# A change to a kernel

A Trainium2 kernel in raw Bass. Each change is traced through the code before it is run; then its result is given, and at the end why.

## The inputs

From the reference program:

~~~python
D_MODEL = 1024
BATCH = 1
SEQ = 256
DEPTH = 2
HEAD_DIM = 64
MOBA_HEADS = 8
MOBA_BLOCK = 256
MOBA_TOPK = 3
SB_HEADS = 8
MLA_HEADS = 8
MLA_Q_LORA = 256
MLA_KV_LORA = 128
MLA_NOPE = 64
MLA_ROPE = 32
MLA_V = 64
MLA_QK = MLA_NOPE + MLA_ROPE
ROPE_THETA = 500000.0
PARTIAL_ROT = HEAD_DIM // 4
Q_BLOCK = 128
D_FF = 2816
N_BRANCH = 3
BRANCH_W = 512
N_SUB = 3
EPS = 1e-6
MOBA_W = MOBA_HEADS * HEAD_DIM
SB_W = SB_HEADS * HEAD_DIM
SPLIT_1 = 3 * MOBA_W
SPLIT_2 = SPLIT_1 + 3 * SB_W
SPLIT_3 = SPLIT_2 + MLA_Q_LORA
SPLIT_4 = SPLIT_3 + MLA_KV_LORA
SPLIT_5 = SPLIT_4 + MLA_ROPE
N_IN = SPLIT_5 + N_BRANCH * D_MODEL
CHUNK = 64
N_MIXERS = 2
N_LAYERS_A = (DEPTH + 1) // 2
N_LAYERS_B = DEPTH // 2
A_HEADS = 8
A_HEAD_DIM = 64
A_V_DIM = 2 * A_HEAD_DIM
T5_BUCKETS = 32
T5_MAX_DIST = 1024
B_HEADS = 16
B_HEAD_DIM = D_MODEL // B_HEADS
LEFT_CHUNKS = 8
BAND = (LEFT_CHUNKS + 1) * CHUNK
MAX_REL = 256
N_EXPERTS = 16
N_GROUPS = 4
E_PER_GROUP = N_EXPERTS // N_GROUPS
TOPK_GROUPS = 1
def setup_inputs(seed=0):
    out = dict(first_inputs(seed))
    for name, value in second_inputs(seed + 1).items():
        if name != "x":
            out[name + "_2"] = value
    return out
def setup_inputs(seed=0):
    import zlib
    import numpy as np
    out = dict(_drawn_inputs(seed))
    spreads = {}
    factors = {'mla_q_norm': 3.23,
     'ada_b_2': 4.241,
     'norm_mix_g_2': 8.0,
     'norm_ffn_g_2': 3.979,
     't5_bias_2': 3.646,
     'a_q_gain_2': 8.0,
     'a_k_gain_2': 8.0,
     'a_lambda_2': 3.836,
     'a_subln_g_2': 8.0,
     'b_q_gain_2': 8.0,
     'b_k_gain_2': 8.0,
     'b_rel_bias_2': 8.0}
    for name, (base, spread) in spreads.items():
        noise = np.random.default_rng([zlib.crc32(name.encode()), seed]).standard_normal(out[name].shape)
        drawn = base * np.exp(spread * noise) if base else spread * noise
        out[name] = __import__('jax').numpy.asarray(drawn.astype(out[name].dtype))
    for name, factor in factors.items():
        out[name] = (out[name] * factor).astype(out[name].dtype)
    return out
~~~

## The kernel

This version passes the check below. Parts that the changes do not touch are left out, as marked.

~~~python
from contextlib import ExitStack
import math
import numpy as np
import concourse.bass as bass
from concourse import mybir
F32 = mybir.dt.float32
F32R = mybir.dt.float32r
ACT = mybir.ActivationFunctionType
ALU = mybir.AluOpType
AX = mybir.AxisListType.X
P = 128
S = 256
NT = S // P
D = 1024
KT = D // P
DEPTH = 2
FF = 2816
HD = 64
NH = 8
W_BR = NH * HD
QL, KVL, ROPE, NOPE = 256, 128, 32, 64
# ... lines 22 to 24 left out
EXP, EF = 16, 512
# ... lines 26 to 38 left out
PARTS = 3
HEAD_CHUNKS = 16
NVEC = DEPTH * 9 + DEPTH * 6
SLICES = 3
UC = 2 * SLICES
# ... lines 44 to 47 left out
NSUB = DEPTH * 3 + DEPTH * 2
FFN_BLOCKS = FF // BLK
MOE_BLOCKS = EXP * EF // BLK
PROJ_W = 6 * 512 + QL + KVL + ROPE
MQ, MK = 1536, 2304
BRANCHES = (2, 0, 1)
SLOT_HEADS = 3 * NH
# ... lines 55 to 66 left out
    blocks, of = [("J", 1)], []
# ... lines 68 to 77 left out
    at = {}
    def use(*what):
        at[what] = len(at)
# ... lines 81 to 96 left out
        self.which, self.slots, self.fills, self.late = which, slots, fills, late
        self.maps = 16 // slots
        self.turns = {s: [] for s in range(slots)}
        for s, name, half in ((q_turns, "qT", 1), (k_turns, "kT", 1), (y_turns, "yT", 0)):
# ... lines 101 to 115 left out
BAND = Heads("b", 16, {0: [(6, 0), (6, 1)], 1: [(7, 0), (7, 1)], 2: [(8, 0), (8, 1)], 3: [(9, 0), (9, 1)], 4: [(10, 0)],
                       5: [(10, 1)], 6: [(11, 0)], 7: [(11, 1)], 11: [(12, 0)], 12: [(12, 1)]}, 4, 6, 9, None)
# ... lines 118 to 156 left out
    at = dict.fromkeys(kinds, 0)
    plan = []
    for step in steps:
# ... lines 160 to 228 left out
def build(nc, wstream, ada_stream, c_in, xin, const_in, vec_in, bgate_in, lam_in, rbias_in, t5_in, rel_in, rw_in, out):
    plan = make_plan()
# ... lines 231 to 241 left out
    with ExitStack() as ctx:
        def sb(name, shape, dt=F32):
            return ctx.enter_context(nc.sbuf_tensor(name, shape, dt))
        def sem(name):
            return ctx.enter_context(nc.semaphore(name))
# ... lines 247 to 252 left out
        tok = sb("tok", [P, NT, D])
        hT_at = nc.sbuf_base
        hT_hi = sb("hT_hi", [P, KT, S], F32R)
        hT_lo = sb("hT_lo", [P, KT, S], F32R)
# ... lines 257 to 274 left out
        end_hi = yT_hi[:, 2:4, :].rearrange("p a s -> p (a s)")
        end_lo = yT_lo[:, 2:4, :].rearrange("p a s -> p (a s)")
        tf_at = nc.sbuf_base
        tf = sb("tf", [P, 2, 512])
# ... lines 279 to 290 left out
        both = pair[:].rearrange("p a t c -> p a (t c)")
# ... lines 292 to 294 left out
        mod = sb("mod", [P, NVEC, KT])
        pick = nc.alloc_sbuf_tensor_at("pick", [P, 2, NT, 4, SLOTS], F32R, offset=nc.sbuf_base)
        c_row = sb("c_row", [P, D])
        ss = sb("ss", [P, 64])
        rs = sb("rs", [P, 64])
# ... lines 300 to 307 left out
        rw_hi = sb("rw_hi", [P, KT * EXP], F32R)
        rw_lo = sb("rw_lo", [P, KT * EXP], F32R)
# ... lines 310 to 316 left out
        logit_exp = rt[0:EXP].rearrange("p a c -> p (a c)")
        acc = ctx.enter_context(nc.psum_tensor("acc", [P, 4, 512], F32))
        gu = ctx.enter_context(nc.psum_tensor("gu", [P, 2, 512], F32))
        tr = ctx.enter_context(nc.psum_tensor("tr", [P, 2, 512], F32))
# ... lines 321 to 326 left out
        pe_used = sem("pe_used")
        tr_full = sem("tr_full")
        tr_free = sem("tr_free")
        th_ready = sem("th_ready")
        tf_ready = sem("tf_ready")
        sg_ready = sem("sg_ready")
        hid_ready = sem("hid_ready")
        rs_req = sem("rs_req")
        rs_done = sem("rs_done")
        acc_read = sem("acc_read")
        hi_part = sem("hi_part")
        x_part = sem("x_part")
        src_ready = sem("src_ready")
# ... lines 340 to 345 stand in the diff
        p_ready = sem("p_ready")
# ... lines 347 to 366 left out
        dve_up = sem("dve_up")
# ... lines 368 to 371 left out
        slice_sum = sem("slice_sum")
        sq_ready = sem("sq_ready")
        ada_done = sem("ada_done")
# ... lines 375 to 392 left out
        gate_made = sem("gate_made")
# ... lines 394 to 412 left out
        split_norms = [k for k in range(1, NSUB) if k < 3 * DEPTH or (k - 3 * DEPTH) % 2 == 0]
# ... lines 414 to 418 left out
        def halves_done(k):
# ... lines 420 to 425 stand in the diff
# ... lines 426 to 567 left out
        def _(act):
# ... lines 569 to 573 left out
            def hi_half(n, h):
                if h == 0:
                    act.wait_ge(landed[slots[n][0]], 16 * (slots[n][1] + 1))
                    act.wait_ge(pe_used, n + 1)
                c = slice(h * D, (h + 1) * D)
                ins = act.activation(w_hi[:, n % PARTS, c], stage[:, n % STAGES, c], ACT.Copy)
                ins.then_inc(hi_ready if h else hi_part, 1)
# ... lines 581 to 597 left out
            def squares(b, srcs):
                for i, (src, width) in enumerate(srcs):
                    ins = act.activation(tok[:, i % 2, 0:width], src, ACT.Square, scale=width ** -0.5,
                                         accum_out=ss[:, i:i + 1])
                    if i < len(srcs) - 1:
                        own(ins)
                ins.then_inc(rs_req, 1)
            def mean_square(request, at, halves, parts=None, read=None, full=None):
                if request > 1:
                    act.wait_ge(rs_req, request - 1)
                for h in range(2):
                    if parts:
                        act.wait_ge(x_ready if h else x_part, parts)
                    if full:
                        act.wait_ge(half_done, full - 1 + h)
                    ins = act.activation(both[:, h, :], halves[h], ACT.Square, scale=D ** -0.5,
                                         accum_out=ss[:, at + 8 * h:at + 8 * h + 1])
                    if h == 0 and read is not None:
                        ins.then_inc(read, 1)
# ... lines 617 to 627 stand in the diff
                        act.wait_ge(tr_full, b["u"] + r + 1)
                        src = tr[:, (b["u"] + r) % 2, :]
                    else:
                        act.wait_ge(tf_ready, b["tf"] + r + 1)
# ... lines 632 to 634 left out
                    act.activation(d, src[:, 0:w], ACT.Copy).then_inc(th_ready, 1)
            def ffn(b, nb, k):
                peeled, turns = block_order(nb)
                n0, g0 = b["n"], b["hid"]
                if k == 2:
                    act.activation(rw_hi[:], rw[:], ACT.Copy).then_inc(rwhi_ready, 1)
                    act.wait_ge(lam_dot, 1)
                    act.activation(lam_s[:, 2:4], lam_s[:, 0:2], ACT.Exp).then_inc(lam_exp, 1)
                if k == 2:
                    act.dma_start(z_mix[:, 0, :], c_in[1].partition_broadcast(P)).then_inc(c_ld, 16)
                if k == 3:
                    act.wait_ge(c_ld, 32)
                    act.activation(z_mix[:, 1, :], z_mix[:, 0, :], ACT.Silu).then_inc(c_ready, 1)
                def silu(g, i=0):
                    act.wait_ge(pe_used, n_b(g) + 1 + PARTS + STAGES * i)
                    if not isinstance(i, int) or g >= 1:
                        act.wait_ge(hid_ready, g0 + g + 2 * i)
                    first = isinstance(i, int) and g == 0
                    src = acc[:, 0:NT, 0:BLK] if first else gu[:, :, 0:BLK]
                    act.activation(pair[:, 0], src, ACT.Silu).then_inc(sg_ready, 1)
                def n_b(g):
                    return n0 + 1 if g == 0 else n0 + 3 * g
                def turn_hi(g, u, i=0):
                    act.wait_ge(tr_full, u + 1 + 2 * i)
                    if not isinstance(i, int) or g >= 1:
                        act.wait_ge(pe_used, n0 + 3 * g + 1 + 1 + PARTS + STAGES * i)
                    act.activation(hid_hi, tr[:, u % 2, :], ACT.Copy).then_inc(th_ready, 1)
                def block_(g, i=0):
                    if not isinstance(i, int) or g > 1:
                        hi(n0 + 3 * g - 1, i)
                    silu(g - 1, i)
                    hi(n0 + 3 * g, i)
                    hi(n0 + 3 * g + 1, i)
                    turn_hi(g - 1, hidden_turn(b["u"], g - 1), i)
                for g in range(1, 1 + peeled):
                    block_(g)
                with act.Fori(0, turns) as i:
                    block_(1 + peeled, i)
                    block_(2 + peeled, i)
                hi(n0 + 3 * nb - 1)
                silu(nb - 1)
                act.wait_ge(tr_full, hidden_turn(b["u"], nb - 1) + 1)
                act.wait_ge(pe_used, n0 + 1 + PARTS)
                act.activation(end_hi, tr[:, hidden_turn(b["u"], nb - 1) % 2, :], ACT.Copy).then_inc(th_ready, 1)
                ahead(n0 + 3 * nb)
# ... lines 680 to 936 left out
            def mixer(b, l):
# ... lines 938 to 1048 left out
                sigmoid(FILL_BLOCK[SLOT_HEADS - 3])
# ... lines 1050 to 1060 stand in the diff
            for t in range(NT):
                by_root(plan[0][1], 0, t)
            hi(0)
            for at, (step, b) in enumerate(plan):
                kind = step[0]
                if kind == "norm":
                    k = step[1]
# ... lines 1068 to 1077 stand in the diff
                        mean_square(norm_request(b, k, 1), 1, row_halves(1), NT * (k - 1) + 2)
# ... lines 1079 to 1090 stand in the diff
                        high(1)
                        by_root(b, k, 1)
                    else:
                        high(0)
                        hi(1)
                        high(1)
                    high(2)
                    if chunks:
                        hi(b["n"] + 2)
                    high(3)
                elif kind == "ffn" and not step[3]:
                    ffn(b, step[2], step[1])
                elif kind == "ffn":
                    l = (step[1] - 3 * DEPTH) // 2
                    act.wait_ge(count_ready, l + 1)
                    most = act.value_load(fullest_i[0:1, 0:1], min_val=0, max_val=S)
                    with act.If(most <= SLOTS):
                        moe(b, l)
# ... lines 1109 to 1115 stand in the diff
                    mixer(b, step[1])
                elif kind == "backT":
                    take_hi(b, 4, hT_hi, True)
                elif kind == "out":
                    for c in range(2, 4):
                        hi(b["n"] + c)
# ... lines 1122 to 1128 stand in the diff
                        act.activation((h_hi, h_lo)[part][:, t, half * 512:(half + 1) * 512], h_banks[j % 6],
                                       ACT.Copy).then_inc(h_ready, 1)
        @block.vector
        def _(dve):
            ups = 0
            turn, per_turn = 0, 0
            def own(ins):
                nonlocal ups
                ups += 1
                ins.then_inc(dve_up, 1)
                dve.wait_ge(dve_up, ups + per_turn * turn)
# ... lines 1140 to 1151 left out
            def lo_half(n, h, parts):
                dve.wait_ge(hi_ready, n + 1) if h else dve.wait_ge(hi_part, parts)
                c = slice(h * D, (h + 1) * D)
                ins = dve.tensor_tensor(w_lo[:, n % PARTS, c], stage[:, n % STAGES, c],
                                        w_hi[:, n % PARTS, c].bitcast(F32), ALU.subtract)
                if h:
                    ins.then_inc(chunk_ready, 1)
            def flat(ap):
                return ap.rearrange("p a b -> p (a b)")
            def take_lo(b, rounds, dst_hi, dst_lo, cols=None, width=(512, 512, 512, 512)):
                def rest(r):
                    dve.wait_ge(th_ready, b["th"] + r + 1)
                    w = width[r]
                    src = tf[:, (b["tf"] + r) % 2, 0:w] if cols else tr[:, (b["u"] + r) % 2, 0:w]
                    dve.tensor_tensor(flat(dst_lo[:, 2 * r:2 * r + w // S, :]), src,
                                      flat(dst_hi[:, 2 * r:2 * r + w // S, :]).bitcast(F32),
                                      ALU.subtract).then_inc(tr_free, 1)
# ... lines 1169 to 1175 left out
                            ins = dve.tensor_scalar(tf[:, (b["tf"] + r) % 2, a * S:(a + 1) * S],
                                                    tr[:, (b["u"] + r) % 2, a * S:(a + 1) * S], c0, c1, ALU.mult, op1)
# ... lines 1178 to 1196 left out
            def ada_bias(at, width, i=0):
# ... lines 1198 to 1201 left out
                else:
                    dst, bias = mod_flat[:, bass.ds(at + 2 * UC * i, width)], vec[:, bass.ds(base + 2 * UC * i, width)]
# ... lines 1204 to 1223 left out
            def late_gate():
# ... lines 1225 to 1229 left out
                dve.nop().then_inc(gate_made, 1)
            def factors(k):
                scale, gate = mods[:, k, 1, :], mods[:, k, 2, :]
# ... lines 1233 to 1235 left out
                ins = dve.scalar_tensor_tensor(scale, scale, 1.0, gain("pre"), ALU.add, ALU.mult)
                if 0 < k < 6:
                    own(dve.scalar_tensor_tensor(gate, gate, 1.0, gain("post"), ALU.add, ALU.mult))
                    if k % 3 != 1:
                        own(dve.tensor_scalar(gate, gate, 0.5, None, ALU.mult))
                else:
                    own(ins)
                if k:
                    dve.nop().then_inc(gate_made, 1)
            def ffn(b, k, nb):
                peeled, turns = block_order(nb)
                n0, g0, th0 = b["n"], b["hid"], b["th"]
                sg, hid = pair[:, 0], pair[:, 1]
# ... lines 1249 to 1253 left out
                def turn_lo(g, i=0, to=(hid_hi, hid_lo)):
                    dve.wait_ge(th_ready, th0 + g + 1 + 2 * i)
# ... lines 1256 to 1639 left out
            def mixer(b, l):
# ... lines 1641 to 1810 left out
                for s_ in range(SLOT_HEADS, len(MIX_FILL)):
# ... lines 1812 to 1817 stand in the diff
                if t == 0:
                    dve.wait_ge(gate_in, 16 * (k + 1))
                for h in range(2):
                    c = slice(512 * h, 512 * h + 512)
                    if k < 6:
                        dve.wait_ge(rs_req, resid_request(b, t)) if h else dve.wait_ge(acc_read, NT * k + t + 1)
                    elif t == 0:
                        dve.wait_ge(half_done, halves_done(k))
                    elif k % 2:
                        dve.wait_ge(whole_done, (k - 3 * DEPTH) // 2 + 1)
                    else:
                        dve.wait_ge(pe_used, b["n"] + PARTS)
                    dve.tensor_tensor(gated[:, c], acc[:, 2 * t + h, :], tok[:, 0, c], ALU.mult).then_inc(dve_up, 1)
                ups += 2
                if k < 6:
                    dve.wait_ge(rs_done, resid_request(b, t))
                if after:
                    dve.wait_ge(rs_done, norm_request(after, k + 1, 0))
                for h in range(2):
                    c = slice(512 * h, 512 * h + 512)
                    dve.wait_ge(dve_up, ups - 1 + h)
# ... lines 1839 to 1843 left out
                    ins.then_inc(x_ready if h else x_part, 1)
            factors(0)
            for at, (step, b) in enumerate(plan):
                kind = step[0]
                if kind == "norm":
                    k = step[1]
                    def scaled(r):
# ... lines 1851 to 1866 stand in the diff
                        dve.wait_ge(chunk_ready, b["n"])
                        dve.wait_ge(rs_done, norm_request(b, k, 0))
                        next_low(b["n"], 1)
# ... lines 1870 to 1877 stand in the diff
                    if k == 0 or not chunks:
                        if k == 0:
                            lo(0)
                        rest(0)
                        scaled(1)
                        scaled(2)
                        rest(1)
# ... lines 1885 to 1890 stand in the diff
                        scaled(1)
                        dve.wait_ge(rs_done, norm_request(b, k, 1))
                        lo_half(b["n"] + 1, 1, 0)
                        rest(1)
# ... lines 1895 to 1975 left out
        def _(pe):
            def mm3(dst, l_hi, l_lo, r_hi, r_lo, start, stop, signal=None):
                ins = pe.matmul(dst, l_hi, r_hi, start=start, stop=False, skip_group_check=True)
                if signal is not None:
                    ins.then_inc(signal, 1)
                pe.matmul(dst, l_hi, r_lo, start=False, stop=False, skip_group_check=True)
# ... lines 1982 to 2014 stand in the diff
                                            w_hi[:, s, k * 512:k * 512 + width], start=False, stop=r % 2 == 1 and k == 3,
# ... lines 2016 to 2023 stand in the diff
                s = n % PARTS
# ... lines 2025 to 2031 left out
                if t:
                    ins.then_inc(pe_used, 1)
            def last_rows(n, t, lhs):
                s = n % PARTS
                for h in range(2):
                    for k in range(2):
# ... lines 2038 to 2045 stand in the diff
                for k in ks:
                    l_hi, l_lo = lhs(k, t)
                    for h in range(2):
                        c = slice(k * D + h * 512, k * D + (h + 1) * 512)
                        ins = mm3(acc[:, 2 * t + h, :], l_hi, l_lo, w_hi[:, s, c], w_lo[:, s, c], False, last and k == 1)
                return ins
# ... lines 2052 to 2080 left out
            def low_rows(n, lhs):
# ... lines 2082 to 2088 left out
                ins.then_inc(pe_used, 1)
            def turn(u, srcs, i=0, per=0, scaled=None):
                if scaled is None:
                    pe.wait_ge(tr_free, u + 1 + per * i)
                else:
                    pe.wait_ge(tf_ready, scaled)
                for j, src in enumerate(srcs):
# ... lines 2096 to 2102 stand in the diff
                    first = isinstance(i, int) and g == 0
# ... lines 2104 to 2114 left out
                def block_(g, i=0):
                    up(n0 + 3 * g - 1, 0, g, i)
                    turn_hidden(g - 1, i)
# ... lines 2118 to 2124 stand in the diff
                for g in range(1, 1 + peeled):
# ... lines 2126 to 2134 left out
                def of(hi_part, lo_part):
                    return lambda k, t: tuple(v[:, (2 * k + t) * P:(2 * k + t + 1) * P] for v in (hi_part, lo_part))
                prev, last = n0 + 3 * g + 1, n0 + 3 * g + 2
# ... lines 2138 to 2141 left out
                row_part(prev, 0, (1,), of(hid_hi, hid_lo), False)
                pe.wait_ge(tr_free, hidden_turn(b["u"], g) + 1 + 2)
# ... lines 2144 to 2150 stand in the diff
                def bank(what):
# ... lines 2152 to 2263 left out
            def moe_dense(b):
# ... lines 2265 to 2286 left out
                def down(p, i, last):
                    pe.wait_ge(tr_free, u0 + 4 * p + 3 + 1 + 2 + 4 * i)
                    for h in range(2):
# ... lines 2290 to 2292 left out
                        for e in range(2):
                            for t in range(NT):
# ... lines 2295 to 2299 left out
                                if last and h == 1 and e == 1 and t == 0:
                                    ins.then_inc(half_done, 1)
                    ins.then_inc(whole_done if last else chunk_ready, 1 if last else PER_PAIR)
# ... lines 2303 to 2308 left out
                pe.nop().then_inc(pe_used, 3 * MOE_BLOCKS)
                for p in range(PAIRS):
                    expert_pair(p, last=p == PAIRS - 1)
                pe.wait_ge(whole_done, moe_first.index(n0) + 1)
# ... lines 2313 to 2319 stand in the diff
                    return b["u"] + hd.tr_at[what]
                def copied(*what):
                    pe.wait_ge(tr_free, u_of(*what) + 1 + 2)
                def half(c, t, dst, k0, first, last, ks=range(4)):
# ... lines 2324 to 2326 left out
                    for k in ks:
                        cols = slice(k * 512, (k + 1) * 512)
# ... lines 2329 to 2331 left out
                def take_turn(name, half, r):
                    at = 512 * half + 2 * r * P + (1024 if name == "kT" else 0)
                    if name == "yT":
                        if hd.which == "a":
                            pe.wait_ge(src_ready, b["src"] + 5 + half)
# ... lines 2337 to 2376 left out
                def out(s_):
# ... lines 2378 to 2385 left out
                        pe.wait_ge(fill_out[1], f0 + 3)
# ... lines 2387 to 2393 stand in the diff
                columns(n0 + 4, lambda t: acc[:, t, :], 0, 4, True, False)
# ... lines 2395 to 2418 left out
                last = hd.slots - 1
                out(last)
                pe.wait_ge(o_free, b["ov"] + last)
# ... lines 2422 to 2424 left out
                half(13, 1, acc[:, 2, :], 0, True, False).then_inc(pe_used, 1)
# ... lines 2426 to 2428 left out
                half(14, 0, acc[:, 1, :], 4, False, True, range(2, 4)).then_inc(half_used, 1)
# ... lines 2430 to 2436 stand in the diff
                def copied(*what):
                    pe.wait_ge(tr_free, u_of(*what) + 1 + 2)
                def part(c, t, dst, k0, ks, first, last):
# ... lines 2440 to 2442 left out
                    for k in ks:
                        cols = slice(k * 512, (k + 1) * 512)
# ... lines 2445 to 2480 left out
                def out(s_):
# ... lines 2482 to 2488 left out
# ... lines 2489 to 2495 stand in the diff
                columns(n0 + 4, lambda t: acc[:, t, :], 0, 4, True, False)
# ... lines 2497 to 2555 left out
                part(13, 1, acc[:, 2, :], 0, range(2, 4), False, False).then_inc(pe_used, 1)
# ... lines 2557 to 2561 left out
                chunk_wait(n0 + 15)
# ... lines 2563 to 2569 stand in the diff
                    return b["u"] + MIX_TR[what]
                def copied(*what):
                    pe.wait_ge(tr_free, u_of(*what) + 1 + 2)
                def half(c, t, dst, k0, first, last, src=(hT_hi, hT_lo)):
# ... lines 2574 to 2576 left out
                    for k in range(4):
                        cols = slice(k * 512, (k + 1) * 512)
                        ins = mm3(dst, *(v[:, k0 + k, t * P:(t + 1) * P] for v in src), w_hi[:, n % PARTS, cols],
                                  w_lo[:, n % PARTS, cols], first and k == 0, last and k == 3)
                    ins.then_inc(pe_used if t else half_used, 1)
                def up_q(t, pair_):
                    n = n0 + 4
                    for o, w in ((0, 512), (512, 256)):
                        for k in range(2):
                            cols = slice(k * 768 + o, k * 768 + o + w)
                            ins = mm3(pair_[:, o // 512, 0:w], yT_hi[:, k, t * P:(t + 1) * P], yT_lo[:, k, t * P:(t + 1) * P],
                                      w_hi[:, n % PARTS, cols], w_lo[:, n % PARTS, cols], k == 0, k == 1)
                    ins.then_inc(pe_used if t else half_used, 1)
                def up_kv(t, pair_):
                    n = n0 + 5
                    for h in range(2):
                        cols = slice(h * 512, h * 512 + 512)
                        ins = mm3(pair_[:, h, :], yT_hi[:, 2, t * P:(t + 1) * P], yT_lo[:, 2, t * P:(t + 1) * P],
                                  w_hi[:, n % PARTS, cols], w_lo[:, n % PARTS, cols], True, True)
                    ins.then_inc(pe_used if t else half_used, 1)
                def m_turns(r0):
# ... lines 2598 to 2604 stand in the diff
                turn(u_of("cT", 1), [proj[:, t, c0 + QL:c0 + QL + P] for t in range(NT)])
# ... lines 2606 to 2725 left out
                last = SLOT_HEADS - 1
# ... lines 2727 to 2735 left out
            pe.nop().then_inc(pe_used, PARTS)
            pe.wait_ge(ld, 16 * N_LD)
# ... lines 2738 to 2747 stand in the diff
                    most = pe.value_load(fullest_i[0:1, 0:1], min_val=0, max_val=S)
                    with pe.If(most <= SLOTS):
                        moe(b, l)
                    with pe.Else():
                        moe_dense(b)
# ... lines 2753 to 2761 stand in the diff
                        turn(b["u"] + r, merged(r))
                    last_fill()
                elif kind == "out":
                    def of(c):
                        return lambda k, t: tuple(v[:, 2 * c + k, t * P:(t + 1) * P] for v in (hT_hi, hT_lo))
# ... lines 2767 to 2773 left out
                    rows(b["n"] + 1, of(1), False, False)
                    for t in range(NT):
                        for c in range(2, 4):
# ... lines 2777 to 2786 stand in the diff
                    pe.wait_ge(rw_ready, 1)
                    for t in range(NT):
                        for k in range(KT):
# ... lines 2790 to 2796 stand in the diff
                    for t in range(NT):
                        ins = pe.transpose(tr[:, b["u"] % 2, t * EXP:(t + 1) * EXP], logit_exp[:, t * P:(t + 1) * P],
                                           ident[0:EXP, 0:EXP])
# ... lines 2800 to 2852 left out
    at = 0
    def tiles(m, kt, width):
        return m.reshape(kt, P, width).transpose(1, 0, 2)
    def add(block, pitch=None):
        nonlocal at
        kt, width = block.shape[1], block.shape[2]
# ... lines 2859 to 2861 left out
    def ffn(blocks):
        held = None
        for g, u, d in blocks:
            for half in range(2):
                r = slice(512 * half, 512 * half + 512)
                add(np.concatenate([tiles(g[r], 4, BLK), tiles(u[r], 4, BLK)], 2))
            if held is not None:
                add(held)
            held = tiles(d, 2, D)
        add(held)
# ... lines 2872 to 2874 left out
    def col_blocks(m, width=512):
        for half in range(2):
# ... lines 2877 to 2880 left out
        def columns(c, part, width=512):
            add(tiles(w_in[512 * part:512 * part + 512, c:c + width], 4, width), 512)
        for part in range(2):
            columns(3072, part, PROJ_W - 3072)
        for part in range(2):
# ... lines 2886 to 2888 left out
        for part in range(2):
# ... lines 2890 to 2902 left out
    for l, which in enumerate("ab"):
# ... lines 2904 to 2928 left out
        cols = np.concatenate([np.asarray(p).reshape(-1, P).T for p in parts], 1)
# ... lines 2930 to 2936 left out
    for name, src in (("a_q", "a_q_gain_2"), ("a_k", "a_k_gain_2"), ("b_q", "b_q_gain_2"), ("b_k", "b_k_gain_2")):
# ... lines 2938 to 2960 left out
~~~

## The check

Each version is built for the chip and then run in the instruction-level simulator with its race detector on. The run must end, and the outputs must be finite and agree with the reference within bounds. A version can fail by a data race, a semaphore race, a deadlock, NaN or inf, wrong values, a read of memory that it has not written, or a refusal by the build. The simulator fills memory that was never written with NaN and refuses most reads of bytes that still belong to an earlier tile. The race detector takes semaphore waits and drains, with what follows from them, as order. Queue order serves between TensorE's matmuls and transposes, except in the row-tile case below; on another engine it does not order a compute instruction's write after an earlier compute instruction's read, whatever the distance. It also counts as data races, when nothing orders them, two engines on one PSUM bank and 32-partition quadrant, reads included; two matmuls from different row tiles of one tiling mode into one bank and quadrant; and two Pool instructions in which different Q7 cores both read or both write the same 16 partitions, the cores being counted from each operand's start partition. A wait on an engine's compute instruction covers its earlier compute instructions. Most reads of SBUF or PSUM bytes last written under another tensor's name are refused, padding included.

## Change 1, to the kernel above

~~~diff
--- before.py
+++ after.py
@@ -340,6 +340,11 @@
         x_ready = sem("x_ready")
         whole_done = sem("whole_done")
         half_done = sem("half_done")
+        last_half = sem("last_half")
+        row_read = sem("row_read")
+        turn_half = sem("turn_half")
+        pair_read = sem("pair_read")
+        hi_two = sem("hi_two")
         s_full = sem("s_full")
         s_free = sem("s_free")
         m_ready = sem("m_ready")
@@ -420,6 +425,8 @@
             return 2 * min(k + 1, 3 * DEPTH) + max(0, k + 1 - 3 * DEPTH)
         def norm_request(b, k, t):
             return b["req"] - NT + 2 * t + 2 if 1 <= k <= 6 else b["req"] + t + 1
+        def turned_pair(r):
+            return gu if r % 2 else tr
         def resid_request(b, t):
             return b["req"] + 2 * t + 1
         ident, ones, tri = cst("ident"), cst("ones"), cst("tri")
@@ -617,11 +624,16 @@
                 ins.then_inc(rs_req, 1)
             def row_halves(t):
                 return [x[:, t, 512 * h:512 * h + 512] for h in range(2)]
-            def gated_square(b, k, t):
-                if t:
-                    act.wait_ge(pe_used, b["n"] + PARTS)
-                mean_square(resid_request(b, t), NT + t, [acc[:, 2 * t + h, :] for h in range(2)], read=acc_read,
-                            full=None if t else halves_done(k))
+            def gated_square(b, k):
+                mean_square(resid_request(b, 0), NT, [acc[:, h, :] for h in range(2)], read=acc_read, full=halves_done(k))
+            def second_square(b, k):
+                act.wait_ge(rs_req, resid_request(b, 1) - 1)
+                act.wait_ge(pe_used, b["n"] + PARTS)
+                act.activation(both[:, 1, :], acc[:, 3, :], ACT.Square, scale=D ** -0.5,
+                               accum_out=ss[:, NT + 9:NT + 10]).then_inc(acc_read, 1)
+                act.wait_ge(row_read, k + 1)
+                act.activation(both[:, 0, :], acc[:, 2, :], ACT.Square, scale=D ** -0.5,
+                               accum_out=ss[:, NT + 1:NT + 2]).then_inc(rs_req, 1)
             def take_hi(b, rounds, dst, plain, width=512):
                 for r in range(rounds):
                     if plain:
@@ -1050,11 +1062,13 @@
                 sigmoid(FILL_BLOCK[SLOT_HEADS - 1])
                 hi(n0 + MIX_CHUNKS)
                 hi(n0 + MIX_CHUNKS + 1)
+            def half_by_root(b, k, t, half):
+                act.wait_ge(rs_done, norm_request(b, k, t))
+                c = slice(512 * half, 512 * half + 512)
+                act.activation(tok[:, 1 - t, c], x[:, t, c], ACT.Copy, scale=rs[:, t:t + 1]).then_inc(src_ready, 1)
             def by_root(b, k, t):
-                act.wait_ge(rs_done, norm_request(b, k, t))
                 for half in range(2):
-                    c = slice(512 * half, 512 * half + 512)
-                    act.activation(tok[:, 1 - t, c], x[:, t, c], ACT.Copy, scale=rs[:, t:t + 1]).then_inc(src_ready, 1)
+                    half_by_root(b, k, t, half)
             act.wait_ge(ld, 16 * N_LD)
             for t in range(NT):
                 mean_square(norm_request(plan[0][1], 0, t), t, row_halves(t))
@@ -1068,10 +1082,14 @@
                     chunks = k < 3 * DEPTH or (k - 3 * DEPTH) % 2 == 0
                     def high(r):
                         t, half = r // 2, r % 2
-                        act.wait_ge(tf_ready, b["tf"] + r + 1)
-                        act.activation(hT_hi[:, 4 * half:4 * half + 4, t * P:(t + 1) * P],
-                                       tf[:, (b["tf"] + r) % 2, :].rearrange("p (c s) -> p c s", c=4),
-                                       ACT.Copy).then_inc(th_ready, 1)
+                        for two in range(2):
+                            act.wait_ge(pair_read if two else turn_half, 4 * k + r + 1)
+                            for j in range(2):
+                                c = 4 * half + 2 * two + j
+                                ins = act.activation(hT_hi[:, c, t * P:(t + 1) * P],
+                                                     turned_pair(r)[:, two, j * P:(j + 1) * P], ACT.Identity,
+                                                     scale=mod[:, 3 * k + 1, c:c + 1], bias=mod[:, 3 * k, c:c + 1])
+                            ins.then_inc(th_ready if two else hi_two, 1)
                     if k and not chunks:
                         mean_square(norm_request(b, k, 0), 0, row_halves(0), NT * (k - 1) + 1)
                         by_root(b, k, 0)
@@ -1079,12 +1097,21 @@
                         high(0)
                         by_root(b, k, 1)
                         high(1)
+                    elif k and k <= 6:
+                        mean_square(norm_request(b, k, 0), 0, row_halves(0), NT * (k - 1) + 1)
+                        hi_half(b["n"] + 1, 0)
+                        half_by_root(b, k, 0, 0)
+                        second_square(plan[at - 1][1], k - 1)
+                        high(0)
+                        half_by_root(b, k, 0, 1)
+                        hi_half(b["n"] + 1, 1)
+                        mean_square(norm_request(b, k, 1), 1, row_halves(1), NT * (k - 1) + 2)
+                        high(1)
+                        by_root(b, k, 1)
                     elif k:
                         mean_square(norm_request(b, k, 0), 0, row_halves(0), NT * (k - 1) + 1)
                         hi_half(b["n"] + 1, 0)
                         by_root(b, k, 0)
-                        if k <= 6:
-                            gated_square(plan[at - 1][1], k - 1, 1)
                         high(0)
                         hi_half(b["n"] + 1, 1)
                         mean_square(norm_request(b, k, 1), 1, row_halves(1), NT * (k - 1) + 2)
@@ -1109,7 +1136,7 @@
                     with act.Else():
                         moe_dense(b)
                 elif kind == "resid" and step[1] < 6:
-                    gated_square(b, step[1], 0)
+                    gated_square(b, step[1])
                 elif kind == "heads":
                     two_maps(b) if step[1] == "a" else heads(b, BAND)
                 elif kind == "mixer":
@@ -1122,7 +1149,7 @@
                     ahead(b["n"] + 4)
                 elif kind == "route":
                     act.wait_ge(logits_made, step[1] + 1)
-                    act.activation(logit_exp, gu[0:EXP, 1, 0:S], ACT.Exp, scale=-1.0).then_inc(th_ready, 1)
+                    act.activation(logit_exp, acc[0:EXP, 3, 0:S], ACT.Exp, scale=-1.0).then_inc(th_ready, 1)
                     for j in range(8):
                         act.wait_ge(h_full, 8 * step[1] + j + 1)
                         part, t, half = j // 4, j // 2 % 2, j % 2
@@ -1812,6 +1839,23 @@
                     for t in range(NT):
                         take_block(s_, t)
                     lo(n0 + MIX_CHUNKS + s_ - SLOT_HEADS)
+            def second_gated(k, b, h):
+                nonlocal ups
+                c = slice(512 * h, 512 * h + 512)
+                if h:
+                    dve.wait_ge(acc_read, NT * k + 2)
+                    ups += 1
+                else:
+                    dve.wait_ge(last_half, k + 1)
+                dve.tensor_tensor(tok[:, 0, c], acc[:, 2 + h, :], tok[:, 0, c],
+                                  ALU.mult).then_inc(dve_up if h else row_read, 1)
+            def second_sum(k, b):
+                dve.wait_ge(rs_done, resid_request(b, 1))
+                for h in range(2):
+                    c = slice(512 * h, 512 * h + 512)
+                    dve.wait_ge(dve_up, ups) if h else dve.wait_ge(row_read, k + 1)
+                    dve.scalar_tensor_tensor(x[:, 1, c], tok[:, 0, c], rs[:, NT + 1:NT + 2], x[:, 1, c],
+                                             ALU.mult, ALU.add).then_inc(x_ready if h else x_part, 1)
             def residual(k, b, t, after=None):
                 nonlocal ups
                 gated, row = tok[:, 1 - t, :], x[:, t, :]
@@ -1851,16 +1895,21 @@
                         dve.wait_ge(tr_full, b["u"] + r + 1)
                         if r >= 2:
                             dve.wait_ge(tr_free, b["u"] + r + 1)
-                        for j in range(4):
-                            c = 4 * (r % 2) + j
-                            ins = dve.tensor_scalar(tf[:, (b["tf"] + r) % 2, j * P:(j + 1) * P],
-                                                    tr[:, (b["u"] + r) % 2, j * P:(j + 1) * P],
-                                                    mod[:, 3 * k + 1, c:c + 1], mod[:, 3 * k, c:c + 1], ALU.mult, ALU.add)
-                        ins.then_inc(tf_ready, 1)
+                        for two in (1, 0):
+                            if two == 0:
+                                dve.wait_ge(hi_two, 4 * k + r + 1)
+                            for j in range(2):
+                                c, at = 4 * (r % 2) + 2 * two + j, (2 * two + j) * P
+                                ins = dve.tensor_scalar(tf[:, (b["tf"] + r) % 2, at:at + P],
+                                                        turned_pair(r)[:, two, j * P:(j + 1) * P],
+                                                        mod[:, 3 * k + 1, c:c + 1], mod[:, 3 * k, c:c + 1],
+                                                        ALU.mult, ALU.add)
+                            ins.then_inc(pair_read if two else tf_ready, 1)
                     def rest(r):
                         t, half = r // 2, r % 2
                         at = (slice(None), slice(4 * half, 4 * half + 4), slice(t * P, (t + 1) * P))
                         dve.wait_ge(th_ready, b["th"] + r + 1)
+                        dve.wait_ge(tf_ready, b["tf"] + r + 1)
                         dve.tensor_tensor(hT_lo[at], tf[:, (b["tf"] + r) % 2, :].rearrange("p (c s) -> p c s", c=4),
                                           hT_hi[at].bitcast(F32), ALU.subtract).then_inc(tr_free, 1)
                     if k == 3 * DEPTH + 2:
@@ -1870,8 +1919,10 @@
                         dve.wait_ge(next_lo, 2)
                         dve.nop().then_inc(chunk_ready, 1)
                     chunks = k < 3 * DEPTH or (k - 3 * DEPTH) % 2 == 0
-                    if k and chunks and k < 3 * DEPTH + 2:
+                    if k and chunks and k <= 6:
+                        second_gated(k - 1, plan[at - 1][1], 0)
                         lo_half(b["n"] + 1, 0, split_norms.index(k) + 1)
+                        second_gated(k - 1, plan[at - 1][1], 1)
                     scaled(0)
                     if k == 3 * DEPTH + 2:
                         lo_half(b["n"] + 1, 0, split_norms.index(k) + 1)
@@ -1885,6 +1936,14 @@
                         rest(2)
                         if k == 0:
                             lo(b["n"] + 1)
+                    elif k <= 6:
+                        rest(0)
+                        second_sum(k - 1, plan[at - 1][1])
+                        lo_half(b["n"] + 1, 1, 0)
+                        scaled(1)
+                        rest(1)
+                        scaled(2)
+                        rest(2)
                     else:
                         residual(k - 1, plan[at - 1][1], 1)
                         rest(0)
@@ -1982,33 +2041,45 @@
                 return pe.matmul(dst, l_lo, r_hi, start=False, stop=stop, skip_group_check=True)
             def chunk_wait(n, i=0, rounds=1):
                 pe.wait_ge(chunk_ready, n + 1 + STAGES * rounds * i)
-            def norm_round(u, tf0, r, src0):
+            def norm_round(b, r):
                 t, half = r // 2, r % 2
-                pe.wait_ge(src_ready, src0 + r + 1)
-                pe.wait_ge(tf_ready, tf0 + r - 1) if r >= 2 else pe.wait_ge(tr_free, u + r + 1)
+                pe.wait_ge(src_ready, b["src"] + r + 1)
+                if r >= 2:
+                    pe.wait_ge(tf_ready, b["tf"] + r - 1)
+                    pe.wait_ge(th_ready, b["th"] + r - 1)
+                elif r == 0:
+                    pe.wait_ge(tr_free, b["u"] + 2)
                 for j in range(4):
                     c = 4 * half + j
-                    ins = pe.transpose(tr[:, (u + r) % 2, j * P:(j + 1) * P], tok[:, 1 - t, c * P:(c + 1) * P], ident)
+                    ins = pe.transpose(turned_pair(r)[:, j // 2, j % 2 * P:(j % 2 + 1) * P],
+                                       tok[:, 1 - t, c * P:(c + 1) * P], ident)
+                    if j == 1:
+                        ins.then_inc(turn_half, 1)
                 ins.then_inc(tr_full, 1)
             def normed(b, part):
                 def ready(t):
                     if part == 0 and t == 1:
-                        norm_round(b["u"] - 4, b["tf"] - 4, 3, b["src"] - 4)
+                        norm_round(plan[0][1], 3)
                     pe.wait_ge(tr_free, b["u"] - 1 + part + 2 * t)
                 return ready
-            def first_columns(b, dst, width=512):
+            def first_columns(k_norm, norm, b, dst, width=512):
                 for t in range(NT):
                     for part in range(2):
                         r, n = 2 * t + part, b["n"] + part
                         s = n % PARTS
                         if t == 0:
                             chunk_wait(n)
-                        pe.wait_ge(th_ready, b["th"] - 3 + r)
                         for k in range(4):
+                            if k == 0:
+                                pe.wait_ge(hi_two, 4 * k_norm + r + 1)
+                            elif k == 2:
+                                pe.wait_ge(th_ready, b["th"] - 3 + r)
                             lhs = hT_hi[:, 4 * part + k, t * P:(t + 1) * P]
                             for w in (w_hi, w_lo):
                                 pe.matmul(dst(t), lhs, w[:, s, k * 512:k * 512 + width], start=r % 2 == 0 and k == 0 and w is w_hi,
                                           stop=False, skip_group_check=True)
+                        if r < 3:
+                            norm_round(norm, r + 1)
                         pe.wait_ge(tr_free, b["u"] - 1 + r)
                         for k in range(4):
                             ins = pe.matmul(dst(t), hT_lo[:, 4 * part + k, t * P:(t + 1) * P],
@@ -2016,8 +2087,6 @@
                                             skip_group_check=True)
                         if t:
                             ins.then_inc(pe_used, 1)
-                        if t == 0:
-                            norm_round(b["u"] - 4, b["tf"] - 4, 2 + part, b["src"] - 4)
             def columns(n, dst, k0, kts, first, last, width=512, src=(hT_hi, hT_lo), i=0, pitch=512, ready=None,
                         only=range(NT)):
                 chunk_wait(n, i)
@@ -2038,8 +2107,8 @@
                         l_hi, l_lo = lhs(k, t)
                         c = slice(k * D + h * 512, k * D + (h + 1) * 512)
                         ins = mm3(acc[:, 2 * t + h, :], l_hi, l_lo, w_hi[:, s, c], w_lo[:, s, c], False, k == 1)
-                    if t == 0:
-                        ins.then_inc(half_done, 1)
+                    if t == 0 or h == 0:
+                        ins.then_inc(last_half if t else half_done, 1)
                 return ins
             def row_part(n, t, ks, lhs, last):
                 s = n % PARTS
@@ -2096,7 +2165,7 @@
                     rows_ = src.shape[-1]
                     ins = pe.transpose(tr[0:rows_, u % 2, j * P:(j + 1) * P], src, ident)
                 ins.then_inc(tr_full, 1)
-            def ffn(b, nb, k=None):
+            def ffn(norm, b, nb, k):
                 peeled, turns = block_order(nb)
                 n0, g0 = b["n"], b["hid"]
                 def up(n, half, g, i=0, ready=None):
@@ -2118,7 +2187,7 @@
                     up(n0 + 3 * g, 1, g, i)
                     down(n0 + 3 * g + 1, g - 1, isinstance(i, int) and g == 1, False, i)
                 if k:
-                    first_columns(b, lambda t: acc[:, t, :])
+                    first_columns(k, norm, b, lambda t: acc[:, t, :])
                 else:
                     for half in range(2):
                         up(n0 + half, half, 0, ready=normed(b, half))
@@ -2144,7 +2213,7 @@
                 chunk_wait(last)
                 last_rows(last, 0, of(end_hi, end_lo))
                 row_part(prev, 1, (0, 1), of(hid_hi, hid_lo), False).then_inc(pe_used, 1)
-                row_part(last, 1, (0, 1), of(end_hi, end_lo), True).then_inc(pe_used, 1)
+                last_rows(last, 1, of(end_hi, end_lo)).then_inc(pe_used, 1)
             def moe(b, l):
                 n0 = b["n"]
                 u0 = b["u"]
@@ -2313,7 +2382,7 @@
                 pe.nop().then_inc(chunk_ready, PER_PAIR)
             def small_mm(dst, lhs, rhs, start=True, stop=True):
                 return pe.matmul(dst, lhs, rhs, start=start, stop=stop, skip_group_check=True)
-            def heads(b, hd):
+            def heads(norm, b, hd):
                 n0, f0, per = b["n"], b["fo"], hd.maps
                 width = HD * per
                 def u_of(*what):
@@ -2387,7 +2456,7 @@
                     small_mm(o[:, 0:width], pT[:, 0:128], proj[:, 0, at:at + width])
                     small_mm(o[:, P:P + width], pT[:, 128:256], proj[:, 0, at:at + width], True, False)
                     small_mm(o[:, P:P + width], pT[:, 256:384], proj[:, 1, at:at + width], False, True).then_inc(o_full, 1)
-                first_columns(b, lambda t: acc[:, t, :])
+                first_columns(3 * DEPTH + 2, norm, b, lambda t: acc[:, t, :])
                 for part in range(2):
                     columns(n0 + 2 + part, lambda t: acc[:, 2 + t, :], 4 * part, 4, part == 0, part == 1)
                 pe.wait_ge(pre_out, b["po"] + 1)
@@ -2430,7 +2499,7 @@
                 half(15, 0, acc[:, 0, :], 4, False, True).then_inc(half_done, 1)
                 half(14, 1, acc[:, 3, :], 4, False, True).then_inc(pe_used, 1)
                 half(15, 1, acc[:, 2, :], 4, False, True).then_inc(pe_used, 1)
-            def two_maps(b):
+            def two_maps(norm, b):
                 n0, f0 = b["n"], b["fo"]
                 def u_of(*what):
                     return b["u"] + MAP_TR[what]
@@ -2489,7 +2558,7 @@
                     small_mm(o[:, 0:P], pT[:, 0:128], proj[:, 0, at:at + P])
                     small_mm(o[:, P:2 * P], pT[:, 128:256], proj[:, 0, at:at + P], True, False)
                     small_mm(o[:, P:2 * P], pT[:, 256:384], proj[:, 1, at:at + P], False, True).then_inc(o_full, 1)
-                first_columns(b, lambda t: acc[:, t, :])
+                first_columns(3 * DEPTH, norm, b, lambda t: acc[:, t, :])
                 for c in range(2):
                     columns(n0 + 2 + c, lambda t: acc[:, 2 + t, :], 4 * c, 4, c == 0, c == 1)
                 pe.wait_ge(pre_out, b["po"] + 1)
@@ -2563,7 +2632,7 @@
                 part(15, 0, acc[:, 0, :], 4, range(2, 4), False, True).then_inc(half_done, 1)
                 part(14, 1, acc[:, 3, :], 4, range(2, 4), False, True).then_inc(pe_used, 1)
                 part(15, 1, acc[:, 2, :], 4, range(4), False, True).then_inc(pe_used, 1)
-            def mixer(b, l):
+            def mixer(norm, b, l):
                 n0, f0, o0 = b["n"], b["fo"], b["ov"]
                 c0 = 6 * 512
                 def u_of(*what):
@@ -2598,7 +2667,7 @@
                     for r in range(r0, r0 + 2):
                         at = (MQ if r < 4 else MK) + QK_C * 2 * (r % 4)
                         turn(u_of("mT", r), [proj[:, t, at + QK_C * j:at + QK_C * (j + 1)] for j in range(2) for t in range(NT)])
-                first_columns(b, lambda t: acc[:, t, 0:PROJ_W - c0], PROJ_W - c0)
+                first_columns(3 * l + 1, norm, b, lambda t: acc[:, t, 0:PROJ_W - c0], PROJ_W - c0)
                 columns(n0 + 2, lambda t: acc[:, 2 + t, :], 0, 4, True, False)
                 pe.wait_ge(src_ready, b["src"] + 1)
                 turn(u_of("cT", 0), [proj[:, t, c0 + k * P:c0 + (k + 1) * P] for k in range(2) for t in range(NT)])
@@ -2738,10 +2807,11 @@
             for step, b in plan:
                 kind = step[0]
                 if kind == "norm":
-                    for r in range(3 if step[1] == 0 else 2 if step[1] < 3 * DEPTH or (step[1] - 3 * DEPTH) % 2 == 0 else 4):
-                        norm_round(b["u"], b["tf"], r, b["src"])
+                    norm = b
+                    for r in range(3 if step[1] == 0 else 1 if step[1] in split_norms else 4):
+                        norm_round(norm, r)
                 elif kind == "ffn" and not step[3]:
-                    ffn(b, step[2], step[1])
+                    ffn(norm, b, step[2], step[1])
                 elif kind == "ffn":
                     l = (step[1] - 3 * DEPTH) // 2
                     pe.wait_ge(count_ready, l + 1)
@@ -2753,9 +2823,9 @@
                         pe.wait_ge(tr_full, b["u"] + MOE_BLOCKS)
                         pe.nop().then_inc(tr_full, MOE_TURNS - MOE_BLOCKS)
                 elif kind == "heads":
-                    two_maps(b) if step[1] == "a" else heads(b, BAND)
+                    two_maps(norm, b) if step[1] == "a" else heads(norm, b, BAND)
                 elif kind == "mixer":
-                    last_fill = mixer(b, step[1])
+                    last_fill = mixer(norm, b, step[1])
                 elif kind == "backT":
                     pe.wait_ge(mg_ready, b["mg"] - 2)
                     for r in range(2):
@@ -2777,10 +2847,10 @@
                             if t == 0:
                                 pe.wait_ge(tr_free, b["u"] + c - 1)
                                 chunk_wait(b["n"] + c)
-                            if t == 0 and c == 3:
-                                last_rows(b["n"] + c, t, of(c))
-                                continue
-                            ins = row_part(b["n"] + c, t, (0, 1), of(c), c == 3)
+                            if c == 3:
+                                ins = last_rows(b["n"] + c, t, of(c))
+                            else:
+                                ins = row_part(b["n"] + c, t, (0, 1), of(c), False)
                             if t:
                                 ins.then_inc(pe_used, 1)
                 elif kind == "route":
@@ -2790,7 +2860,7 @@
                             if k % 4 == 0:
                                 pe.wait_ge(tr_free, b["u"] - 4 + 2 * t + k // 4 + 1 + 2)
                             e, cols = slice(k * EXP, (k + 1) * EXP), slice(t * P, (t + 1) * P)
-                            ins = mm3(gu[0:EXP, 1, cols], rw_hi[:, e], rw_lo[:, e], hT_hi[:, k, cols], hT_lo[:, k, cols],
+                            ins = mm3(acc[0:EXP, 3, cols], rw_hi[:, e], rw_lo[:, e], hT_hi[:, k, cols], hT_lo[:, k, cols],
                                       k == 0, k == KT - 1)
                     ins.then_inc(logits_made, 1)
                     pe.wait_ge(th_ready, b["th"] + 1)
~~~

### Trace

1. The hunks in order.
- Semaphores `last_half`, `row_read`, `turn_half`, `pair_read` and `hi_two` are added.
- `turned_pair(r)` names both banks of `tr` (r even) or both of `gu` (r odd).
- ACT: `gated_square` keeps row 0. `second_square` reads acc bank 3, then bank 2, into `ss` columns 11 and 3.
- ACT: `by_root` is split by half. `high(r)` reads PSUM directly and takes `scale` and `bias` from `mod`. There is a new branch for 1 <= k <= 6.
- Route logits move from gu bank 1 to acc bank 3, for ACT's read and PE's write.
- DVE: `second_gated` and `second_sum` are added. `scaled` reads bank 1, then bank 0. `rest` gains a `tf_ready` wait. The k <= 6 order is new.
- PE: `norm_round` writes turned pairs. `first_columns` interleaves rounds 1 to 3. `last_rows` signals `last_half`. `ffn`, `heads`, `two_maps` and `mixer` take `norm`. Split norms issue only round 0.

2. Do the banks collide inside one round? Round 0 writes tr bank 0 (j=0,1, `turn_half`), then bank 1 (j=2,3, `tr_full`). ACT reads bank 0 after `turn_half`. DVE reads bank 1 after `tr_full` and increments `pair_read`. ACT takes bank 1 after that, and DVE takes bank 0 only after `dve.wait_ge(hi_two, 4 * k + r + 1)`. At every point the two engines hold different banks. Each of the three counters rises by one per round and four per norm, so 4k+r+1 matches for k=0 (1..4), k=5 (21..24) and k=9 (37..40).

3. Is a pair reused too early? Round 2 returns to `tr`; it waits `tf_ready` b.tf+1 (DVE done with round 0) and `th_ready` b.th+1 (ACT done). Round 3 waits for +2 of each on gu. Round 0 waits `tr_free` b.u+2, which covers both old tr turns. Round 1 has no gu wait of its own. Its `src_ready` follows `rs_done`, itself behind the residual row that consumed the previous sublayer, whose printed FFN case read gu before its down matmul. After round 3, `first_columns` at r=3 waits `tr_free` b.u+2 = norm.u+6, which is `rest(3)`.

4. Second residual row, k=1, resid request base R. PE's `last_rows(last, 1)` ends bank 2 with `last_half`, then bank 3 with `pe_used`. DVE multiplies bank 2 while ACT squares bank 3. ACT enters bank 2 after `row_read`, DVE enters bank 3 after `acc_read` = 2. Request order is R+1, R+2, R+3, R+4, and `second_square` increments `rs_req` only on its last instruction, so both `ss` columns 11 and 3 precede it. The scratch `both` is guarded by `rs_req` at R+2. The in-place write to `tok[:, 0]` follows row 0's reads through `dve_up`. `mixer`'s `out` also signals `last_half` once, so k+1 holds for k=0..5.

5. Does the new order deadlock for 1 <= k <= 6?
- ACT runs square 0, half-root, second square, `high(0)`, half-root, `hi_half`, square 1, `high(1)`.
- DVE runs gated 0, `lo_half`, gated 1, `scaled(0)`, `rest(0)`, `second_sum`, `lo_half`, `scaled(1)`.
- PE runs round 0, chunk n high products, round 1, low products, then chunk n+1, whose `lo_half` precedes `scaled(1)`.
- Round 2 needs `by_root(1)`, after `high(1)`, after `scaled(1)`'s `pair_read`.
Each wait points at something earlier on its producer's queue. For k=8, round 1 needs `by_root(0)` and chunk n0, both ahead of DVE's `scaled(1)`.

6. Route: acc bank 3 was last read by residual row 1. Round 2's `src_ready` follows that row's `x_ready`, so the logits come later. `pe.wait_ge(th_ready, b["th"] + 1)` keeps the PE work after it behind the Exp. The list `h_banks` is left out.

7. The new operands of `high`: `scale=mod[:, 3 * k + 1, c:c + 1], bias=mod[:, 3 * k, c:c + 1]`. Formerly only DVE read these bytes in the norm, and ACT read `tf` after `tf_ready`, which carried the DVE order. That wait is gone from `high`. As pointer operands they are legal: the Trainium skill's ScalarE page allows per-partition scale and bias. What orders them after DVE's writes to `mod`?

8. For k >= 1, ACT's `mean_square` waits `x_part`/`x_ready` from DVE's residual of k-1. If `factors(k)` lies before that residual on DVE, as `gate_made` suggests, the chain holds; its call lines are left out.

9. For k=0 there is no residual. DVE runs `factors(0)` directly before its plan loop, writing `mods[:, 0, 1, :]` through `scalar_tensor_tensor(scale, scale, 1.0, gain("pre"), ...)`. Its signal is `own(ins)`, on `dve_up`; the `gate_made` increment is under `if k:`. The next DVE instruction is `scaled(0)`, which begins with a wait on `tr_full`, and its first signal to ACT is `pair_read`.

10. ACT at k=0 waits `ld`, takes `mean_square` with no `parts`, then `by_root` on `rs_done`, then `hi(0)` on `landed` and `pe_used`, then `high(0)` with `two` = 0 on `turn_half` >= 1. That value comes from PE's round 0, which waits `src_ready` 1 (ACT) and `tr_free` 2. The initial `tr_free` credit's line is not printed, but no DVE increment stands between `factors(0)` and `scaled(0)`, so a DVE credit would come before `factors(0)`. The `rs_done` chain starts from ACT's own squares. PE's prologue is `pe_used` and `ld` alone.

11. So at k=0, r=0, two=0, ACT reads `mod[:, 1, 0:1]`, `mod[:, 1, 1:2]` and the shift columns with no printed order after DVE's `factors(0)`. The Trainium skill's overview says engines run in parallel and synchronise only through semaphores. The `two` = 1 half is covered, since `pair_read` follows a DVE instruction issued after `factors(0)`. The modulation also hangs on the ada stream, so ACT may arrive before the bytes exist; a read of unwritten data would then be a second symptom.

12. Ranking: the unordered cross-engine read of `mod` at the first norm is met first and does not depend on schedule. Steps 2 to 6 show no other certain fault. An unseen ACT wait on `dve_up` could close it, but the printed k=0 path has none. The forecast is a data race on `mod`, with a read of unwritten or NaN data as the alternative symptom.

Verdict before the run: it fails with a data race (chance of passing: 22 in 100).

### Result

The version failed with a data race.

~~~text
RaceCondition: Single-core race (core 0)
READ(mod) without proper synchronization with prior op WRITE(mod) which is DVE instruction #17, but this READ is only synchronized with DVE instructions through #10.
Prior Instruction I-3881 : DVE TensorTensor wait:S[slice_sum]>=8 out=[dt.float32@mod_set:[[240, 128], [1, 16]]] in=[dt.float32@mod_set:[[240, 128], [1, 16]], dt.float32@vec_set:[[379, 128], [1, 16]]] op=AluOpType.add  update:S[ada_done]++1
Current Instruction I-1495 : ACT Activation wait:S[turn_half]>=1 out=[dt.float32r@hT_hi_set:[[2048, 128], [1, 128]]] in=[dt.float32@tr_set:[[1024, 128], [1, 128]], dt.float32@mod_set:[[240, 128], [1, 1]], dt.float32@mod_set+8:[[240, 128], [1, 1]], 0] func=ActivationFunctionType.Identity 
~~~

## Trying a fix

Step 11 found this fault: ACT I-1495, behind `turn_half` >= 1, reads `mod` scale and shift columns, while DVE #17 writes `mod` with `ada_done` and ACT is ordered only through #10. DVE must signal after `factors(0)`; waiting before PE's round 0 orders its turns too.

~~~diff
--- before.py
+++ after.py
@@ -346,4 +346,5 @@
         pair_read = sem("pair_read")
         hi_two = sem("hi_two")
+        mod_ready = sem("mod_ready")
         s_full = sem("s_full")
         s_free = sem("s_free")
@@ -1892,4 +1893,5 @@
                 if kind == "norm":
                     k = step[1]
+                    dve.nop().then_inc(mod_ready, 1)
                     def scaled(r):
                         dve.wait_ge(tr_full, b["u"] + r + 1)
@@ -2809,4 +2811,5 @@
                 if kind == "norm":
                     norm = b
+                    pe.wait_ge(mod_ready, step[1] + 1)
                     for r in range(3 if step[1] == 0 else 1 if step[1] in split_norms else 4):
                         norm_round(norm, r)
~~~

`own(ins)` waits for the scale write, so the DVE `nop` after it carries every earlier `mod` write. PE waits for that count before round 0, and ACT's `turn_half` wait inherits the order. DVE enters each norm without needing its round 0, so a deadlock is unlikely. The remaining risks are one more semaphore and a hidden race in the turned pairs, the second residual row or left-out uses of acc bank 3. Chance of passing: 66 in 100.

The patched version passed the check.

The pass confirms that the missing order on `mod` was the fault. The patch cures it: DVE increments `mod_ready` only behind `factors(0)`, though the patched version was not run on a chip. In the first norm it gives up one overlap: PE's round 0 now waits for the modulation. In norms 1 to 6 `row_read` already gives ACT this order. A wait on ACT before the first `high(0)` would also do.

## Why change 1 failed

The rule is the check's: semaphore waits and drains, with what follows from them, give order between engines. In the kernel before the change only DVE read `mod` in the norm, and ACT's `high` waited on `tf_ready`, a DVE signal issued after those reads. A chip can be harmed too (not run): the Trainium skill's overview says engines run in parallel and synchronise only through semaphores, so ACT may read an unfinished shift or scale.

The trace in hindsight. Steps 9 to 11 decided it. Step 9 names the scale write in `factors(0)`; the message names an earlier add over shift and scale, which step 11 only touches through "the ada stream". Step 8 leaned on left-out call lines, step 10 on the unprinted `tr_free` credit, step 12 on a possible unseen wait. The result settles that no such wait covered the reported write. The patched version's pass shows that the check finds no fault in the bank sharing of steps 2 to 6, with PE's round 0 now held behind `mod_ready`. NaN as an alternative symptom did not show.

To carry over. When a read moves from the engine that wrote the bytes to another engine, find for every trip, the first included, the semaphore wait or drain that orders the read after the last write; waits that serve later trips may be missing on the first.
